# A change to a kernel

A Trainium2 kernel in raw Bass. Each change is traced through the code before it is run; then its result is given, and at the end why.

## The inputs

From the reference program:

~~~python
D_MODEL = 1024
BATCH = 1
SEQ = 2048
DEPTH = 1
CHUNK = 64
WINDOW = 128
WINDOW_CHUNKS = WINDOW // CHUNK
N_Q_HEADS = 8
N_KV_HEADS = 2
Q_PER_KV = N_Q_HEADS // N_KV_HEADS
HEAD_DIM = 64
ATTN_WIDTH = N_Q_HEADS * HEAD_DIM
KV_WIDTH = N_KV_HEADS * HEAD_DIM
SSM_WIDTH = D_MODEL // 2
SSM_GROUP = 16
SSM_GROUPS = SSM_WIDTH // SSM_GROUP
SSM_STATE = 64
DT_MIN = 1e-3
DT_MAX = 1e-1
N_BRANCHES = 2
IN_WIDTH = ATTN_WIDTH + 2 * KV_WIDTH + SSM_WIDTH + N_BRANCHES * D_MODEL
D_FF = 2816
CONV_WIDTH = 3
REL_BUCKETS = 32
REL_MAX_DIST = 128
RMS_EPS = 1e-6
NEG_INF = -1e30
kernel_name = "hybrid_swa_sink_s5_convffn_block"
~~~

The reference program's inputs, by name, type and shape:

~~~text
x: float32 [1, 2048, 1024]
w_in: float32 [1, 1024, 3328]
attn_sinks: float32 [1, 8]
w_attn_branch: float32 [1, 512, 1024]
lam_re: float32 [1, 32, 64]
lam_im: float32 [1, 32, 64]
log_dt: float32 [1, 32]
ssm_b_re: float32 [1, 32, 64, 16]
ssm_b_im: float32 [1, 32, 64, 16]
ssm_c_re: float32 [1, 32, 16, 64]
ssm_c_im: float32 [1, 32, 16, 64]
ssm_d: float32 [1, 512]
w_glu: float32 [1, 512, 512]
b_glu: float32 [1, 512]
w_ssm_branch: float32 [1, 512, 1024]
w_out: float32 [1, 1024, 1024]
rel_bias: float32 [32, 8]
norm_mix: float32 [1, 1024]
norm_ffn: float32 [1, 1024]
w_up: float32 [1, 1024, 5632]
conv_w: float32 [1, 3, 5632]
conv_b: float32 [1, 5632]
w_down: float32 [1, 2816, 1024]
norm_final: float32 [1024]
~~~

## The kernel

This version passes the check below. Parts that the changes do not touch are left out, as marked.

~~~python
from contextlib import ExitStack
import numpy as np
import concourse.bass as bass
from concourse import mybir
F32 = mybir.dt.float32
F32R = mybir.dt.float32r
I32 = mybir.dt.int32
BF16 = mybir.dt.bfloat16
ALU = mybir.AluOpType
ACT = mybir.ActivationFunctionType
AX = mybir.AxisListType
P = 128
SEQ, D = 2048, 1024
T = 1024
BLOCKS = SEQ // T
HALF = 512
TT = T // P
KD = D // P
HD, QH = 64, 8
CH = 64
SW, SG, SC, SS = 512, 32, 16, 64
STEP = 8
PAIRS = SG // 2
NCH = T // STEP
# ... lines 25 to 30 stand in the diff
U_GLU = N_IN
U_MERGE = U_GLU + N_GLU
U_OUT = U_MERGE + N_MERGE
U_FFN = U_OUT + N_OUT
UNITS = U_FFN + 4 * GROUPS + 2 * GROUPS
S_UNITS = U_OUT + 4 * GROUPS
TB_W, TB_T, TB_V, TB_C, TB_N = 0, 256, 512, 1024, 1280
K = 1024
ARENA = 212736
def rel_bucket(rel):
    nb, max_exact = 16, 8
    n = np.abs(rel)
    large = max_exact + (np.log(np.maximum(n, 1) / max_exact) / np.log(128 / max_exact)
# ... lines 44 to 51 stand in the diff
    with ExitStack() as ctx:
        base_t = ctx.enter_context(nc.sbuf_tensor("arena", [P, ARENA // 4], F32))
        base = nc.sbuf_base - ARENA
        assert base >= 0 and base_t is not None
        def at(name, kib, shape, dt=F32):
            return nc.alloc_sbuf_tensor_at(name, [P] + shape, dt, offset=base + int(kib * K))
        def sem(name):
            return ctx.enter_context(nc.semaphore(name))
        def wait(eng, s, v):
            if not isinstance(v, int) or v > 0:
                eng.wait_ge(s, v)
# ... lines 63 to 67 left out
        xin = at("xin", 96, [TT, D])
# ... lines 69 to 79 left out
        v_even = at("v_even", 152.5, [TT + 1, P])
# ... lines 81 to 89 left out
        tbl = [at(f"tbl{i}", 160 + 5 * i, [TB_N]) for i in range(3)]
        bias = at("bias", 170, [3, 4, P])
# ... lines 92 to 107 left out
        def keep(name, shape, dt=F32):
# ... lines 109 to 113 left out
        ident = keep("ident", [P])
        kprev = keep("kprev", [CH])
        vprev = keep("vprev", [P])
# ... lines 117 to 121 left out
        rho = keep("rho", [PAIRS])
# ... lines 123 to 128 left out
        rstd = keep("rstd", [TT])
# ... lines 130 to 136 left out
        den = [keep(f"den{i}", [8]) for i in range(2)]
        rec = [keep(f"rec{i}", [8]) for i in range(2)]
        junk = [keep(f"junk{i}", [D // 2]) for i in range(2)]
        ps = ctx.enter_context(nc.psum_tensor("ps", [P, 8, HALF], F32))
# ... lines 141 to 146 left out
        set_in = sem("setup_loaded")
        set_dve = sem("setup_dve")
# ... lines 149 to 155 stand in the diff
        tbl_in = [sem(f"table_loaded{i}") for i in range(3)]
        res_in = [sem(f"residual_loaded{i}") for i in range(4)]
# ... lines 158 to 162 left out
        xn_ready = sem("x_scaled")
# ... lines 164 to 169 left out
        kv_ready = sem("k_v_ready")
# ... lines 171 to 214 left out
        chain_v = sem("dve_order")
# ... lines 216 to 223 left out
        class Order:
            def __init__(self, s):
                self.sem, self.n, self.reg, self.per = s, 0, None, 0
# ... lines 227 to 229 left out
            def settle(self, eng):
                eng.wait_ge(self.sem, self.n if self.reg is None else self.reg * self.per + self.n)
            def link(self, eng, ins):
                self.mark(ins)
                self.settle(eng)
# ... lines 235 to 240 left out
        def three(out, lh, ll, rh, rl, first, last):
            nc.tensor.matmul(out, lh, rh, start=first, stop=False)
            nc.tensor.matmul(out, lh, rl, start=False, stop=False)
            return nc.tensor.matmul(out, ll, rh, start=False, stop=last)
        def f(ap):
# ... lines 246 to 281 stand in the diff
                wait(sp, raw_free[b], n)
                src = A["wu"][bass.ds(unit, 1)].rearrange("u p n -> (u p) n")
# ... lines 284 to 296 stand in the diff
        def _(pool):
            order = Order(chain_p)
            nc.gpsimd.memset(kprev[:, :], 0.0).then_inc(chain_p, 1)
            nc.gpsimd.memset(vprev[:, :], 0.0).then_inc(chain_p, 1)
            nc.gpsimd.memset(halo[:, :, :, :], 0.0).then_inc(chain_p, 1)
            nc.gpsimd.memset(carry[:, :, :], 0.0).then_inc(chain_p, 1)
            def split(n_slot, n_all, b, hi, lo):
                pool.wait_ge(raw_in[b], n_slot * 16 + 16)
                pool.sem_inc(apart, 1)
                nc.gpsimd.tensor_copy(hi, w_raw[b][:, :]).then_inc(hi_made, 1)
                pool.wait_ge(hi_made, n_all + 1)
                nc.gpsimd.tensor_tensor(lo, w_raw[b][:, :], f(hi), ALU.subtract).then_inc(w_ready, 1)
                pool.wait_ge(w_ready, n_all + 1)
                pool.sem_inc(raw_free[b], 1)
# ... lines 311 to 314 left out
            for blk in range(BLOCKS):
# ... lines 316 to 326 left out
                with pool.Fori(1, GROUPS) as g:
                    first = U_FFN + 4 - 6
# ... lines 329 to 340 left out
        def _(act):
            order = Order(chain_a)
            def copy(out, in_, s=None, n=1, **kw):
                ins = nc.scalar.activation(out, in_, kw.pop("func", ACT.Identity), **kw)
                if s is not None:
# ... lines 346 to 410 stand in the diff
                    wait(act, sq_done, blk * 24 + which * 8 + i - 1)
                    nc.scalar.activation(junk[i % 2][:, :].bitcast(BF16), tiles[:, i, :], ACT.Square,
                                         accum_out=ssq[:, i:i + 1]).then_inc(sq_done, 1)
            def root(blk, which, h):
                act.wait_ge(var_ready, blk * 6 + which * 2 + h + 1)
                copy(std[:, 4 * h:4 * h + 4], var[:, 4 * h:4 * h + 4], std_ready, 1, func=ACT.Sqrt)
            def transposed_hi(blk, which, h):
                for n in range(8 * h, 8 * h + 8):
# ... lines 419 to 435 stand in the diff
                squares(blk, 0, xin, 4, 8, x_here)
# ... lines 437 to 439 left out
                def proj_out(n):
                    u, h = n // 2, n % 2
                    cols = slice(h * HALF, (h + 1) * HALF)
                    dst = (qT[:, 8 * h:8 * h + 8, u, :] if u < 4 else kT[:, CH + h * HALF:CH + (h + 1) * HALF] if u == 4
                           else vT[:, cols] if u == 5 else uT[:, u - 6, cols])
                    act.wait_ge(*((s_used, blk * S_UNITS + u + 1) if h else (proj_done, blk * N_IN + u + 1)))
                    src = ps[:, h, :].rearrange("p (a q) -> p a q", q=CH) if u < 4 else ps[:, h, :]
                    copy(dst, src, proj_evac, 1)
# ... lines 448 to 456 stand in the diff
                    copy(v_odd[:, 4 * j:4 * j + 4, :], src)
                    copy(v_even[0:CH, 4 * j:4 * j + 4, :], src[0:CH])
                    order.mark(copy(v_even[CH:, 4 * j + 1:4 * j + 5, :], src[CH:]))
# ... lines 460 to 466 stand in the diff
                for i in range(TT + 2):
                    if 1 <= i <= TT:
# ... lines 469 to 471 left out
                        for q in range(8):
                            nc.scalar.activation(logit[b][:, q, :], logit[b][:, q, :], ACT.Exp,
                                                 bias=nmx[b][:, q:q + 1], accum_out=sum8[b][:, q:q + 1])
# ... lines 475 to 479 left out
                    if 1 <= i <= TT:
                        act.wait_ge(tp_done, blk * TT + j + 1)
                        if blk * TT + j >= 2:
# ... lines 483 to 488 stand in the diff
                act.wait_ge(logits_read, (blk + 1) * TT)
                act.dma_start(tbl[2][:, :], A["tables"][2]).then_inc(tbl_in[2], 16)
                for n in range(PAIRS + 3):
# ... lines 492 to 496 left out
                    if n >= 3:
                        m = n - 3
                        act.wait_ge(y_done, blk * PAIRS + m + 1)
                        if m + 3 < PAIRS:
                            act.wait_ge(h_ready, blk * PAIRS + m + 1)
                            act.dma_start(tbl[m % 3][:, :], A["tables"][m + 3]).then_inc(tbl_in[m % 3], 16)
# ... lines 503 to 546 left out
                def up_out(g, n):
# ... lines 548 to 555 left out
                    act.sem_inc(apart_a, 1)
# ... lines 557 to 584 left out
                per = 9
# ... lines 586 to 591 left out
                act.dma_start(gfin[:, :], bc(A["norm_final"], [P, D])).then_inc(gfin_in, 16)
                added = lambda i: act.wait_ge(dn_evac, blk * 16 * GROUPS + 16 * (GROUPS - 1) + 2 * i + 6)
                squares(blk, 2, xres, 0, 4, added)
# ... lines 595 to 601 stand in the diff
                for i in range(TT):
# ... lines 603 to 605 left out
        def _(dve):
            v = nc.vector
            order = Order(chain_v)
            def link(ins):
                order.link(dve, ins)
            tt, ts, stt = v.tensor_tensor, v.tensor_scalar, v.scalar_tensor_tensor
# ... lines 612 to 620 stand in the diff
                x = sm["t2"][:, :]
                link(ts(k, x, 1.4426950408889634, MAGIC, ALU.mult, ALU.add))
                link(ts(k, k, -MAGIC, -126.0, ALU.add, ALU.max))
                link(stt(r, k, -0.693145751953125, x, ALU.mult, ALU.add))
                link(stt(r, k, -1.4286068203094172e-06, r, ALU.mult, ALU.add))
                link(ts(e, r, 1.0 / 5040, 1.0 / 720, ALU.mult, ALU.add))
                for c in (1.0 / 120, 1.0 / 24, 1.0 / 6, 0.5, 1.0, 1.0):
                    link(tt(e, e, r, ALU.mult))
# ... lines 629 to 719 stand in the diff
                order.mark(v.tensor_scalar(var[:, c], ssq[:, c], 1.0 / D, EPS, ALU.mult, ALU.add))
                order.settle(dve)
                dve.sem_inc(var_ready, 1)
                dve.wait_ge(std_ready, blk * 6 + which * 2 + h + 1)
                link(v.reciprocal(rstd[:, c], std[:, c]))
                link(tt(nt1[:, c], rstd[:, c], rstd[:, c], ALU.mult))
                link(tt(nt2[:, c], nt1[:, c], var[:, c], ALU.mult))
                link(ts(nt1[:, c], nt2[:, c], -0.5, 1.5, ALU.mult, ALU.add))
                link(tt(rstd[:, c], rstd[:, c], nt1[:, c], ALU.mult))
                for i in range(4 * h, 4 * h + 4):
                    emit(i)
            def transposed_lo(blk, which, h):
                for n in range(8 * h, 8 * h + 8):
                    k = n % 8
                    cols = slice(h * HALF, (h + 1) * HALF)
# ... lines 735 to 745 stand in the diff
                        b = m % 2
                        dve.wait_ge(exp_done, blk * TT + m + 1)
                        link(tt(den[b][:, :], sum8[b][:, :], esk[b][:, :], ALU.add))
# ... lines 749 to 751 left out
                    if i >= 2:
# ... lines 753 to 755 left out
                        tt(attn_lo[:, :, cols].rearrange("p j (a q) -> p j a q", a=2),
                           ps[:, 2 + m % 2, :].rearrange("p (a j q) -> p j a q", a=2, j=4),
                           f(attn_hi[:, :, cols]).rearrange("p j (a q) -> p j a q", a=2), ALU.subtract).then_inc(attn_ready, 1)
                    if i < TT:
                        b = i % 2
                        dve.wait_ge(qk_done, blk * TT + i + 1)
# ... lines 762 to 768 stand in the diff
                        dve.wait_ge(logits_read, blk * TT + i + 1)
# ... lines 770 to 773 left out
                        tt(dif[b][:, :], sk, mx8[b][:, :], ALU.subtract).then_inc(max_ready, 1)
                for n in range(PAIRS):
                    b = n % 3
                    dve.wait_ge(tbl_in[b], table_count(blk, n))
# ... lines 778 to 784 left out
                    rot, t1, t2, sc, h = s_rot[b], s_tmp[b], s_tmp2[b], s_scan[b], s_h[b]
                    tt(t1[:, :, :], sin, cosr, ALU.mult)
                    tt(t2[:, :, :], sin, sinr, ALU.mult).then_inc(sin_read, 1)
# ... lines 788 to 802 left out
                    tt(h[:, 1, 1:NCH + 1], t1[:, 1, :], t2[:, 0, :], ALU.add).then_inc(h_ready, 1)
                    dve.wait_ge(h_ready, blk * PAIRS + n + 1)
                    v.tensor_copy(carry[:, n, :], h[:, :, NCH]).then_inc(carry_saved, 1)
# ... lines 806 to 872 left out
                def down_add(g, r):
# ... lines 874 to 879 left out
                    tt(x, x, ps[:, 4 + r % 4, :], ALU.add).then_inc(dn_evac, 1)
# ... lines 881 to 905 left out
                def final(i):
                    if i == 0:
                        dve.wait_ge(gfin_in, 16 * (blk + 1))
                    stt(xres[:, i, :], xres[:, i, :], rstd[:, i:i + 1], gfin[:, :], ALU.mult, ALU.mult).then_inc(o_ready, 1)
                for h in range(2):
                    for r in range(8 * h, 8 * h + 8):
                        down_add(GROUPS - 1, r)
                    norm_scale(blk, 2, h, final)
# ... lines 914 to 947 stand in the diff
                    if k == 0:
                        pe.wait_ge(xn_ready, blk * 16 + which * 8 + 4 * h + 4)
                    if n >= 4:
                        pe.wait_ge(act_ready, blk * 40 + which * 24 + n - 3)
                    for q in range(4):
                        src = xn2[:, q, k * P:(k + 1) * P] if which and h == 0 else xin[:, 4 * h + q, k * P:(k + 1) * P]
# ... lines 954 to 961 left out
            for blk in range(BLOCKS):
# ... lines 963 to 1007 left out
                def pv(i):
# ... lines 1009 to 1011 left out
                    for par in range(2):
                        for g in range(2):
                            vv = (v_even, v_odd)[par][:, i, CH * g:CH * g + CH]
# ... lines 1015 to 1020 stand in the diff
                        proj(12 + i)
# ... lines 1022 to 1028 left out
                for s in range(STEP):
                    if s >= 2:
                        pe.wait_ge(ustep_ready, blk * STEP + s - 1)
                    for q in range(4):
                        src = uT[:, q, :].rearrange("p (n t) -> p t n", t=STEP)[:, s, :]
                        ins = nc.tensor.transpose(ps[:, s % 2, q * P:(q + 1) * P], src, ident[:, :])
                    ins.then_inc(utr_done, 1)
                pe.wait_ge(ustep_ready, (blk + 1) * STEP)
                pe.wait_ge(attn_ready, (blk + 1) * TT)
                for n in range(PAIRS + 3):
# ... lines 1039 to 1045 left out
                    if 1 <= n <= PAIRS:
# ... lines 1047 to 1049 left out
                        pe.wait_ge(tbl_in[b], table_count(blk, m))
# ... lines 1051 to 1161 left out
def lay_out(x, w_in, attn_sinks, w_attn_branch, lam_re, lam_im, log_dt, ssm_b_re, ssm_b_im, ssm_c_re, ssm_c_im,
# ... lines 1163 to 1168 left out
    heads = [h for j in range(4) for h in (j, 4 + j)]
# ... lines 1170 to 1176 left out
    units.append(np.stack([ga, gb, ab], axis=1))
# ... lines 1178 to 1190 left out
    onehot, eye = shape_constants()
    ins = {
        "x": np.asarray(x)[0], "wu": wu, "rel_bias": rel_bias, "sinks": sinks,
        "lam_re": pairs(np.asarray(lam_re)[0]), "lam_im": pairs(np.asarray(lam_im)[0]),
        "log_dt": pairs(np.repeat(np.asarray(log_dt)[0][:, None], SS, axis=1)),
        "b_re": pairs(np.asarray(ssm_b_re)[0]), "b_im": pairs(np.asarray(ssm_b_im)[0]),
        "c_re": pairs(np.asarray(ssm_c_re)[0].transpose(0, 2, 1)), "c_im": pairs(np.asarray(ssm_c_im)[0].transpose(0, 2, 1)),
# ... lines 1198 to 1202 left out
    return {k: np.ascontiguousarray(v) for k, v in ins.items()}
def program(nc, arrays):
# ... lines 1205 to 1211 stand in the diff
    from concourse.bass_utils import run_bass_kernel_spmd
    nc = bacc.Bacc("TRN2", target_bir_lowering=False, num_devices=1)
    arrays = lay_out(**{k: np.asarray(v) for k, v in inputs.items()})
# ... lines 1215 to 1217 left out
~~~

## The check

Each version is built for the chip and then run in the instruction-level simulator with its race detector on. The run must end, and the outputs must be finite and agree with the reference within bounds. A version can fail by a data race, a semaphore race, a deadlock, NaN or inf, wrong values, a read of memory that it has not written, or a refusal by the build. The simulator fills memory that was never written with NaN and refuses most reads of bytes that still belong to an earlier tile.

## Change 1, to the kernel above

~~~diff
--- before.py
+++ after.py
@@ -25,6 +25,7 @@
 FF = 2816
 FT = FF // P
 GROUPS = FT // 2
+NREL = 3 * CH - 1
 EPS = 1e-6
 MASKED = -1e30
 N_IN, N_GLU, N_MERGE, N_OUT = 10, 2, 3 * KD, KD
@@ -44,8 +45,8 @@
                          * (nb - max_exact)).astype(np.int32)
     return (rel > 0).astype(np.int32) * nb + np.where(n < max_exact, n, np.minimum(large, nb - 1))
 def shape_constants():
-    rel = np.arange(2 * CH)[None, :] - CH - np.arange(CH)[:, None]
-    onehot = (rel_bucket(rel).reshape(1, -1) == np.arange(32)[:, None]).astype(np.float32)
+    rel = np.arange(NREL) - (2 * CH - 1)
+    onehot = (rel_bucket(rel)[None, :] == np.arange(32)[:, None]).astype(np.float32)
     eye = np.eye(P, dtype=np.float32)
     return onehot, eye
 def build(nc, A):
@@ -149,7 +150,10 @@
         set_act = sem("setup_act")
         set_pe = sem("setup_pe")
         set_evac = sem("setup_evacuated")
+        s5_in = sem("s5_inputs_loaded")
         set_zero = sem("tables_zeroed")
+        bias_st = sem("bias_table_stored")
+        v_st = sem("state_output_tables_stored")
         set_out = sem("tables_stored")
         x_in = [sem(f"x_loaded{i}") for i in range(4)]
         bias_in = sem("bias_loaded")
@@ -246,36 +250,42 @@
             return ap.bitcast(F32)
         def bc(ap, shape):
             return ap.to_broadcast(shape)
-        off = [0.0]
-        def tmp(name, shape, dt=F32):
-            t = at("set_" + name, off[0], shape, dt)
-            off[0] += (int(np.prod(shape)) * 4 + 31) // 32 * 32 / K
-            assert off[0] <= 176
-            return t
-        onehot = tmp("onehot", [CH * 2 * CH])
-        natb = tmp("natb", [CH * 2 * CH])
-        relb = tmp("relb", [QH])
-        masked = tmp("masked", [CH])
-        zeros = tmp("zeros", [768])
-        lamr, lami, ldt = (tmp(n, [PAIRS]) for n in ("lamr", "lami", "ldt"))
-        bre, bim, cre, cim = (tmp(n, [PAIRS, SC]) for n in ("bre", "bim", "cre", "cim"))
-        bbr, bbi = (tmp(n, [PAIRS, SC]) for n in ("bbr", "bbi"))
-        dskip = tmp("dskip", [SG, SC])
-        sm = {n: tmp(n, [PAIRS]) for n in ("dt", "lrdt", "mag", "th", "k", "r", "half", "sn", "sh", "cs", "abr", "abi",
-                                           "nr", "den", "rden", "cfr", "cfi", "t1", "t2", "e", "pw", "q1r", "q1i",
-                                           "q2r", "q2i")}
-        e2 = tmp("e2", [PAIRS], I32)
-        pwr, pwi = (tmp(n, [PAIRS, STEP + 1]) for n in ("pwr", "pwi"))
-        rvr, rvi = (tmp(n, [PAIRS, STEP]) for n in ("rvr", "rvi"))
-        cpr, cpi = (tmp(n, [PAIRS, STEP + 1, SC]) for n in ("cpr", "cpi"))
-        wsr, wsi = (tmp(n, [PAIRS, STEP, SC]) for n in ("wsr", "wsi"))
-        wt = tmp("wt", [PAIRS, 2, P])
-        kmat = tmp("kmat", [PAIRS, 2, P])
-        tcs = at("set_tcs", 0, [PAIRS, 2, NCH])
-        t_a, t_b = (tmp(n, [PAIRS * (STEP + 1) * SC]) for n in ("t_a", "t_b"))
-        N_SET_IN = 20
-        N_SET_OUT = 1 + 4 + 2 * STEP + 1 + 20
+        def place(first, *named):
+            out = []
+            for name, shape in named:
+                out.append(at("set_" + name, first, shape))
+                first += (int(np.prod(shape)) * 4 + 31) // 32 * 32 / K
+            return out
+        per, vec, powers = [PAIRS], [PAIRS, SC], [PAIRS, STEP + 1]
+        tcs, = place(64, ("tcs", [PAIRS, 2, NCH]))
+        wt, = place(64, ("wt", [PAIRS, 2, P]))
+        t_a, t_b = place(80, ("t_a", [PAIRS * STEP * SC]), ("t_b", [PAIRS * STEP * SC]))
+        kmat, = place(80, ("kmat", [PAIRS, 2, P]))
+        wsr, wsi = place(96, ("wsr", [PAIRS, STEP, SC]), ("wsi", [PAIRS, STEP, SC]))
+        cpr, bbr, bbi = place(116, ("cpr", [PAIRS, STEP + 1, SC]), ("bbr", vec), ("bbi", vec))
+        bre, bim, cre, cim = place(148.5, ("bre", vec), ("bim", vec), ("cre", vec), ("cim", vec))
+        pwr, pwi, rvr, rvi, lamr, lami, ldt = place(
+            152.5, ("pwr", powers), ("pwi", powers), ("rvr", [PAIRS, STEP]), ("rvi", [PAIRS, STEP]),
+            ("lamr", per), ("lami", per), ("ldt", per))
+        short = ("dt", "lrdt", "mag", "th", "k", "r", "half", "sh", "abr", "abi", "nr", "den", "rden", "cfr", "cfi", "e")
+        sm = dict(zip(short, place(155, *((n, per) for n in short))))
+        e2 = at("set_e2", 156, per, I32)
+        long_ = ("sn", "cs", "t1", "t2", "q1r", "q1i", "q2r", "q2i")
+        sm.update(zip(long_, place(157, *((n, per) for n in long_))))
+        dskip, = place(157.5, ("dskip", [SG, SC]))
+        cpi, = place(160, ("cpi", [PAIRS, STEP + 1, SC]))
+        onehot, relb = place(169, ("onehot", [NREL]), ("relb", [QH]))
+        natb, = place(170, ("natb", [NREL]))
+        zeros, = place(172, ("zeros", [768]))
+        N_SET_IN = 12
+        N_S5_IN = 7
+        N_SET_OUT = 1 + 2 * STEP + 1
         block = ctx.enter_context(nc.Block())
+        xs = A["x"].rearrange("(n p) d -> p n d", p=P)
+        def load_x(eng, blk):
+            for j in range(4):
+                eng.dma_start(xin[:, 2 * j:2 * j + 2, :],
+                              xs[:, blk * TT + 2 * j:blk * TT + 2 * j + 2, :]).then_inc(x_in[j], 16)
         @block.sync
         def _(sp):
             def load(n, b, unit):
@@ -284,13 +294,19 @@
                 sp.dma_start(w_raw[b][:, :], src).then_inc(raw_in[b], 16)
             for blk in range(BLOCKS):
                 if blk == 0:
+                    load_x(sp, 0)
                     load(0, 0, 0)
                     load(0, 1, 1)
+                    sp.wait_ge(set_dve, 1)
+                    sp.dma_start(A["tables"][:, :, TB_T:TB_C].rearrange("g p n -> p g n"),
+                                 bc(zeros[:, :].unsqueeze(1), [P, PAIRS, 768])).then_inc(set_zero, 16)
                 first = 1 if blk == 0 else 0
                 with sp.Fori(first, UNITS // 2) as i:
                     for b in range(2):
                         load(i + blk * (UNITS // 2), b, i * 2 + b)
             sp.wait_ge(set_zero, 16)
+            sp.wait_ge(bias_st, 16)
+            sp.wait_ge(v_st, 16 * 4)
             sp.wait_ge(set_out, 16 * N_SET_OUT)
             sp.wait_ge(out_st, 16 * TT * BLOCKS)
         @block.gpsimd
@@ -346,65 +362,69 @@
                     ins.then_inc(s, n)
                 return ins
             act.sem_inc(mg_sig, 2)
+            s5_loads = [(lamr[:, :], A["lam_re"]), (lami[:, :], A["lam_im"]), (ldt[:, :], A["log_dt"]),
+                        (bre[:, :, :], A["b_re"]), (bim[:, :, :], A["b_im"]), (cre[:, :, :], A["c_re"]), (cim[:, :, :], A["c_im"])]
             loads = [(ident[:, :], A["eye"]), (onehot[0:32, :], A["onehot"]), (relb[0:32, :], A["rel_bias"]),
-                     (lamr[:, :], A["lam_re"]), (lami[:, :], A["lam_im"]), (ldt[:, :], A["log_dt"]),
-                     (bre[:, :, :], A["b_re"]), (bim[:, :, :], A["b_im"]), (cre[:, :, :], A["c_re"]), (cim[:, :, :], A["c_im"]),
                      (dskip[0:SC, :, :], A["ssm_d"]), (gain[:, 0, :], A["norm_mix"]), (gain[:, 1, :], A["norm_ffn"]),
                      (bglu[:, :], A["b_glu"]), (convp[:, :, :, :], A["conv"]), (sink[:, 0, 0, :], A["sinks"][:, 0:2]),
                      (sink[:, 0, 1, :], A["sinks"][:, 0:2]), (sink[:, 1, 0, :], A["sinks"][:, 2:4]),
                      (sink[:, 1, 1, :], A["sinks"][:, 2:4])]
+            for o, i in s5_loads:
+                act.dma_start(o, i).then_inc(s5_in, 16)
             for o, i in loads:
                 act.dma_start(o, i).then_inc(set_in, 16)
-            assert len(loads) == N_SET_IN - 1
-            act.wait_ge(set_dve, 1)
-            act.dma_start(A["tables"][:, :, TB_T:TB_C].rearrange("g p n -> p g n"),
-                          bc(zeros[:, :].unsqueeze(1), [P, PAIRS, 768])).then_inc(set_zero, 16)
-            for j in range(4):
-                act.wait_ge(set_pe, j + 1)
-                copy(natb[0:QH, j * 2048:(j + 1) * 2048], ps[0:QH, 4 * (j % 2):4 * (j % 2) + 4, :].rearrange("p a n -> p (a n)"),
-                     set_evac, 1)
-            act.wait_ge(set_evac, 4)
-            nat = natb[0:QH, :].rearrange("h (q k) -> h q k", q=CH)
-            scr = A["bias_scr"].rearrange("v p (g k) -> v p g k", g=4)
-            for gp in range(4):
-                src = nat[2 * gp:2 * gp + 2]
-                dst = scr[:, :, gp, :]
-                def put(v, lo, s):
-                    act.dma_start(dst[v, :, lo:lo + s.shape[2]].rearrange("(h q) k -> h q k", h=2), s).then_inc(set_out, 16)
-                put(2, 0, src)
-                put(1, 0, src[:, :, CH:])
-                put(1, CH, src[:, :, :CH])
-                put(0, 0, src[:, :, CH:])
-                act.dma_start(dst[0, :, CH:], masked[:, :]).then_inc(set_out, 16)
+            assert len(s5_loads) == N_S5_IN and len(loads) == N_SET_IN
+            act.wait_ge(set_pe, 1)
+            copy(natb[0:QH, :], ps[0:QH, 3, 0:NREL], set_evac, 1)
+            act.wait_ge(set_evac, 1)
+            act.dma_start(A["bias_scr"], bc(natb[0:QH, :].unsqueeze(1), [QH, CH, NREL])).then_inc(bias_st, 16)
             act.wait_ge(set_dve, 2)
             copy(sm["sn"][:, :], sm["r"][:, :], func=ACT.Sin)
             copy(sm["sh"][:, :], sm["half"][:, :], set_act, 1, func=ACT.Sin)
-            for j in range(8):
-                act.wait_ge(set_pe, 4 + j + 1)
-                copy(wt[:, 2 * j:2 * j + 2].rearrange("p a b n -> p (a b n)"), ps[:, j % 4, :], set_evac, 1)
-            for j in range(4):
-                act.wait_ge(set_pe, 12 + j + 1)
+            def load_bias(blk):
+                heads = A["bias_scr"].rearrange("(g h) q r -> h g (q r)", h=2)
+                act.wait_ge(bias_st, 16)
+                act.wait_ge(set_zero, 16)
+                for hp in range(2):
+                    src = heads[hp][:, CH - 1:CH - 1 + CH * (NREL - 1)].rearrange("g (q r) -> q g r", q=CH)
+                    rows = slice(CH * hp, CH * hp + CH)
+                    act.dma_start(bias[rows, 2, :, :], src[:, :, 0:2 * CH]).then_inc(bias_in, 16)
+                    act.dma_start(bias[rows, 1, :, 0:CH], src[:, :, CH:2 * CH]).then_inc(bias_in, 16)
+                    act.dma_start(bias[rows, 1, :, CH:], src[:, :, 0:CH]).then_inc(bias_in, 16)
+                    if blk == 0:
+                        act.dma_start(bias[rows, 0, :, 0:CH], src[:, :, CH:2 * CH]).then_inc(bias_in, 16)
+            def store_phases():
+                act.wait_ge(set_dve, 3)
+                act.dma_start(A["tables"][:, :, TB_C:TB_N].rearrange("g p n -> p g n"),
+                              tcs[:, :, :, :].rearrange("p a b n -> p a (b n)")).then_inc(set_out, 16)
+            def store_state_output():
+                act.wait_ge(set_dve, 4)
+                act.wait_ge(set_zero, 16)
                 for g in range(2):
-                    copy(kmat[0:SC, 4 * j:4 * j + 4, g, :], ps[0:SC, 4 + 2 * (j % 2) + g, :].rearrange("p (a n) -> p a n", a=4),
-                         set_evac if g else None)
-            act.wait_ge(set_evac, 16)
-            act.dma_start(A["tables"][:, :, TB_W:TB_T].rearrange("g p n -> p g n"),
-                          wt[:, :, :, :].rearrange("p a b n -> p a (b n)")).then_inc(set_out, 16)
-            act.wait_ge(set_dve, 4)
-            act.wait_ge(set_zero, 16)
-            act.dma_start(A["tables"][:, :, TB_C:TB_N].rearrange("g p n -> p g n"),
-                          tcs[:, :, :, :].rearrange("p a b n -> p a (b n)")).then_inc(set_out, 16)
-            for g in range(2):
-                rows = slice(SS * g, SS * g + SS)
-                for ri, cp in enumerate((cpr, cpi)):
-                    lo = TB_V + ri * 256 + g * P
-                    act.dma_start(A["tables"][:, rows, lo:lo + P].rearrange("g p n -> p g n"),
-                                  cp[rows, :, 1:, :].rearrange("p a t c -> p a (t c)")).then_inc(set_out, 16)
-                for s in range(STEP):
-                    lo = TB_T + g * P + s * SC
-                    act.dma_start(A["tables"][:, s * SC:(s + 1) * SC, lo:TB_T + g * P + P].rearrange("g p n -> p g n"),
-                                  kmat[0:SC, :, g, 0:P - s * SC]).then_inc(set_out, 16)
-            act.wait_ge(set_out, 16 * N_SET_OUT)
+                    rows = slice(SS * g, SS * g + SS)
+                    for ri, cp in enumerate((cpr, cpi)):
+                        lo = TB_V + ri * 256 + g * P
+                        act.dma_start(A["tables"][:, rows, lo:lo + P].rearrange("g p n -> p g n"),
+                                      cp[rows, :, 1:, :].rearrange("p a t c -> p a (t c)")).then_inc(v_st, 16)
+            def s5_tables():
+                act.wait_ge(set_out, 16)
+                for j in range(8):
+                    act.wait_ge(set_pe, 1 + j + 1)
+                    copy(wt[:, 2 * j:2 * j + 2].rearrange("p a b n -> p (a b n)"), ps[:, j % 4, :], set_evac, 1)
+                for j in range(4):
+                    act.wait_ge(set_pe, 9 + j + 1)
+                    for g in range(2):
+                        copy(kmat[0:SC, 4 * j:4 * j + 4, g, :], ps[0:SC, 4 + 2 * (j % 2) + g, :].rearrange("p (a n) -> p a n", a=4),
+                             set_evac if g else None)
+                act.wait_ge(set_evac, 13)
+                act.dma_start(A["tables"][:, :, TB_W:TB_T].rearrange("g p n -> p g n"),
+                              wt[:, :, :, :].rearrange("p a b n -> p a (b n)")).then_inc(set_out, 16)
+                act.wait_ge(set_dve, 5)
+                for g in range(2):
+                    for s in range(STEP):
+                        lo = TB_T + g * P + s * SC
+                        act.dma_start(A["tables"][:, s * SC:(s + 1) * SC, lo:TB_T + g * P + P].rearrange("g p n -> p g n"),
+                                      kmat[0:SC, :, g, 0:P - s * SC]).then_inc(set_out, 16)
             def squares(blk, which, tiles, lo, hi, src_wait):
                 for i in range(lo, hi):
                     src_wait(i)
@@ -419,17 +439,7 @@
                     k = n % 8
                     act.wait_ge(tr_done, blk * 32 + which * 16 + n + 1)
                     copy(act_hi[:, k, h * HALF:(h + 1) * HALF], ps[:, 4 + n % 4, :], hi_done, 1, scale=gain[:, which, k:k + 1])
-            def load_x(blk):
-                for j in range(4):
-                    act.dma_start(xin[:, 2 * j:2 * j + 2, :],
-                                  xs[:, blk * TT + 2 * j:blk * TT + 2 * j + 2, :]).then_inc(x_in[j], 16)
-            xs = A["x"].rearrange("(n p) d -> p n d", p=P)
-            load_x(0)
             for blk in range(BLOCKS):
-                act.dma_start(bias[:, 0, :, :], A["bias_scr"][blk].rearrange("p (g k) -> p g k", g=4)).then_inc(bias_in, 16)
-                act.dma_start(bias[:, 1:3, :, :], A["bias_scr"][1:3].rearrange("v p (g k) -> p v g k", g=4)).then_inc(bias_in, 16)
-                for j in range(2):
-                    act.dma_start(tbl[j][:, :], A["tables"][j]).then_inc(tbl_in[j], 16)
                 x_here = lambda i: act.wait_ge(x_in[i // 2], 16 * (blk + 1))
                 squares(blk, 0, xin, 0, 4, x_here)
                 root(blk, 0, 0)
@@ -448,9 +458,15 @@
                 if blk == 0:
                     act.wait_ge(chain_p, 4)
                 copy(kT[:, 0:CH], kprev[:, :])
-                copy(v_even[CH:, 0, :], vprev[CH:, :])
                 for n in range(12):
                     proj_out(n)
+                    if n == 7:
+                        load_bias(blk)
+                        if blk == 0:
+                            store_phases()
+                if blk == 0:
+                    store_state_output()
+                copy(v_even[CH:, 0, :], vprev[CH:, :])
                 for j in range(2):
                     act.wait_ge(vtr_done, blk * 2 + j + 1)
                     src = ps[:, 6 + j, :].rearrange("p (t n) -> p t n", t=4)
@@ -460,7 +476,11 @@
                 order.settle(act)
                 copy(kprev[:, :], kT[:, T:T + CH])
                 copy(vprev[CH:, :], v_even[CH:, TT, :], kv_ready, 1)
+                if blk == 0:
+                    s5_tables()
                 def attn_out_hi(i):
+                    if blk == 0 and i == 0:
+                        act.wait_ge(set_out, 16 * N_SET_OUT)
                     act.wait_ge(pv_done, blk * TT + i + 1)
                     src = ps[:, 2 + i % 2, :].rearrange("p (a j q) -> p j a q", a=2, j=4)
                     copy(attn_hi[:, :, i * P:(i + 1) * P].rearrange("p j (a q) -> p j a q", a=2), src, ah_done, 1)
@@ -483,6 +503,9 @@
                             act.wait_ge(pv_done, blk * TT + j - 1)
                         copy(probT[j % 2][:, :, :].rearrange("p a n -> p (a n)"),
                              ps[:, 6:8, :].rearrange("p a n -> p (a n)"), pt_ready, 1)
+                act.wait_ge(v_st, 16 * 4)
+                for j in range(2):
+                    act.dma_start(tbl[j][:, :], A["tables"][j]).then_inc(tbl_in[j], 16)
                 for s in range(STEP):
                     act.wait_ge(utr_done, blk * STEP + s + 1)
                     copy(ustep[:, :, s, :], ps[:, s % 2, :].rearrange("p (g c) -> p g c", g=SG), ustep_ready, 1)
@@ -595,7 +618,7 @@
                 root(blk, 2, 0)
                 act.wait_ge(d_free, (blk + 1) * (GROUPS + 1))
                 if blk + 1 < BLOCKS:
-                    load_x(blk + 1)
+                    load_x(act, blk + 1)
                 squares(blk, 2, xres, 4, 8, added)
                 root(blk, 2, 1)
                 outs = A["out"].rearrange("(n p) d -> n p d", p=P)
@@ -612,9 +635,8 @@
             MAGIC = 12582912.0
             dve.sem_inc(mg_evac, 1)
             dve.sem_inc(dn_evac, 4)
-            v.memset(masked[:, :], MASKED)
             v.memset(zeros[:, :], 0.0).then_inc(set_dve, 1)
-            dve.wait_ge(set_in, 16 * (N_SET_IN - 1))
+            dve.wait_ge(s5_in, 16 * N_S5_IN)
             def exp_of(out, x):
                 k, r, e = sm["k"][:, :], sm["t1"][:, :], sm["e"][:, :]
                 link(ts(sm["t2"][:, :], x, -87.0, 88.0, ALU.max, ALU.min))
@@ -629,91 +651,6 @@
                     link(ts(e, e, c, None, ALU.add))
                 link(ts(e2[:, :], k, 127.0, 8388608.0, ALU.add, ALU.mult))
                 link(tt(out, e, e2[:, :].bitcast(F32), ALU.mult))
-            s = {n: t[:, :] for n, t in sm.items()}
-            exp_of(s["dt"], ldt[:, :])
-            link(tt(s["lrdt"], lamr[:, :], s["dt"], ALU.mult))
-            exp_of(s["mag"], s["lrdt"])
-            link(tt(s["th"], lami[:, :], s["dt"], ALU.mult))
-            link(ts(s["k"], s["th"], 1.0 / (2 * np.pi), MAGIC, ALU.mult, ALU.add))
-            link(ts(s["k"], s["k"], -MAGIC, None, ALU.add))
-            c1 = 6.28125
-            c2 = float(np.float32(np.round((2 * np.pi - c1) * 2 ** 20) / 2 ** 20))
-            c3 = float(2 * np.pi - c1 - c2)
-            link(stt(s["r"], s["k"], -c1, s["th"], ALU.mult, ALU.add))
-            link(stt(s["r"], s["k"], -c2, s["r"], ALU.mult, ALU.add))
-            link(stt(s["r"], s["k"], -c3, s["r"], ALU.mult, ALU.add))
-            link(ts(s["r"], s["r"], -3.1415925, 3.1415925, ALU.max, ALU.min))
-            v.tensor_scalar(s["half"], s["r"], 0.5, None, ALU.mult).then_inc(set_dve, 1)
-            dve.wait_ge(set_act, 1)
-            link(tt(s["cs"], s["sh"], s["sh"], ALU.mult))
-            link(ts(s["cs"], s["cs"], -2.0, 1.0, ALU.mult, ALU.add))
-            link(tt(s["abr"], s["mag"], s["cs"], ALU.mult))
-            link(tt(s["abi"], s["mag"], s["sn"], ALU.mult))
-            link(ts(s["nr"], s["abr"], -1.0, None, ALU.add))
-            link(tt(s["t1"], lamr[:, :], lamr[:, :], ALU.mult))
-            link(tt(s["t2"], lami[:, :], lami[:, :], ALU.mult))
-            link(tt(s["den"], s["t1"], s["t2"], ALU.add))
-            link(v.reciprocal(s["rden"], s["den"]))
-            def cmul(outr, outi, ar, ai, br_, bi_, t1, t2, conj=False):
-                link(tt(t1, ar, br_, ALU.mult))
-                link(tt(t2, ai, bi_, ALU.mult))
-                link(tt(outr, t1, t2, ALU.add if conj else ALU.subtract))
-                link(tt(t1, ar, bi_, ALU.mult))
-                link(tt(t2, ai, br_, ALU.mult))
-                link(tt(outi, t1, t2, ALU.subtract if conj else ALU.add))
-            cmul(s["cfr"], s["cfi"], lamr[:, :], lami[:, :], s["nr"], s["abi"], s["t1"], s["t2"], conj=True)
-            link(tt(s["cfr"], s["cfr"], s["rden"], ALU.mult))
-            link(tt(s["cfi"], s["cfi"], s["rden"], ALU.mult))
-            w3 = [P, PAIRS, SC]
-            ta3 = t_a[:, 0:PAIRS * SC].rearrange("p (a c) -> p a c", a=PAIRS)
-            tb3 = t_b[:, 0:PAIRS * SC].rearrange("p (a c) -> p a c", a=PAIRS)
-            cmul(bbr[:, :, :], bbi[:, :, :], bc(sm["cfr"][:, :].unsqueeze(2), w3), bc(sm["cfi"][:, :].unsqueeze(2), w3),
-                 bre[:, :, :], bim[:, :, :], ta3, tb3)
-            link(v.memset(pwr[:, :, 0], 1.0))
-            link(v.memset(pwi[:, :, 0], 0.0))
-            for t in range(1, STEP + 1):
-                cmul(pwr[:, :, t], pwi[:, :, t], pwr[:, :, t - 1], pwi[:, :, t - 1], s["abr"], s["abi"], s["t1"], s["t2"])
-            for t in range(STEP):
-                link(v.tensor_copy(rvr[:, :, t], pwr[:, :, STEP - 1 - t]))
-                link(v.tensor_copy(rvi[:, :, t], pwi[:, :, STEP - 1 - t]))
-            def outer(outr, outi, pr, pi, xr, xi, n, negate):
-                w4 = [P, PAIRS, n, SC]
-                ta = t_a[:, 0:PAIRS * n * SC].rearrange("p (a t c) -> p a t c", a=PAIRS, t=n)
-                tb = t_b[:, 0:PAIRS * n * SC].rearrange("p (a t c) -> p a t c", a=PAIRS, t=n)
-                pr4, pi4 = (bc(q.unsqueeze(3), w4) for q in (pr, pi))
-                xr4, xi4 = (bc(q.unsqueeze(2), w4) for q in (xr, xi))
-                cmul(outr, outi, pr4, pi4, xr4, xi4, ta, tb)
-                if negate:
-                    flat = outi.rearrange("p a t c -> p (a t c)")
-                    link(ts(flat, flat, -1.0, None, ALU.mult))
-            outer(wsr[:, :, :, :], wsi[:, :, :, :], rvr[:, :, :], rvi[:, :, :], bbr[:, :, :], bbi[:, :, :], STEP, False)
-            outer(cpr[:, :, :, :], cpi[:, :, :, :], pwr[:, :, :], pwi[:, :, :], cre[:, :, :], cim[:, :, :], STEP + 1, True)
-            dve.sem_inc(set_dve, 1)
-            link(tt(s["t1"], s["mag"], s["mag"], ALU.mult))
-            link(tt(s["t1"], s["t1"], s["t1"], ALU.mult))
-            link(tt(rho[:, :], s["t1"], s["t1"], ALU.mult))
-            src = (s["cs"], s["sn"])
-            for j in range(3):
-                dst = (s["q1r"], s["q1i"]) if j % 2 == 0 else (s["q2r"], s["q2i"])
-                cmul(dst[0], dst[1], src[0], src[1], src[0], src[1], s["t1"], s["t2"])
-                src = dst
-            qr, qi = src
-            link(v.tensor_copy(tcs[:, :, 0, 0], qr))
-            link(v.tensor_copy(tcs[:, :, 1, 0], qi))
-            n = 1
-            while n < NCH:
-                wn = [P, PAIRS, n]
-                ta = t_a[:, 0:PAIRS * n].rearrange("p (a c) -> p a c", a=PAIRS)
-                tb = t_b[:, 0:PAIRS * n].rearrange("p (a c) -> p a c", a=PAIRS)
-                cmul(tcs[:, :, 0, n:2 * n], tcs[:, :, 1, n:2 * n], tcs[:, :, 0, 0:n], tcs[:, :, 1, 0:n],
-                     bc(tcs[:, :, 0, n - 1:n], wn), bc(tcs[:, :, 1, n - 1:n], wn), ta, tb)
-                n *= 2
-            dg = dskip[0:SC, :, :]
-            dm = t_a[0:SC, 0:SG * SC].rearrange("p (g c) -> p g c", g=SG)
-            link(tt(dm, dg, bc(ident[0:SC, 0:SC].unsqueeze(1), [SC, SG, SC]), ALU.mult))
-            dve.wait_ge(set_evac, 16)
-            km = kmat[0:SC, :, :, 0:SC].rearrange("p a g c -> p (a g) c")
-            v.tensor_tensor(km, km, dm, ALU.add).then_inc(set_dve, 1)
             def norm_scale(blk, which, h, emit):
                 c = slice(4 * h, 4 * h + 4)
                 dve.wait_ge(sq_done, blk * 24 + which * 8 + 4 * h + 4)
@@ -735,11 +672,108 @@
                     dve.wait_ge(hi_done, blk * 40 + which * 24 + n + 1)
                     stt(act_lo[:, k, cols], ps[:, 4 + n % 4, :], gain[:, which, k:k + 1], f(act_hi[:, k, cols]),
                         ALU.mult, ALU.subtract).then_inc(act_ready, 1)
+            def norm_x(blk, h):
+                norm_scale(blk, 0, h, lambda i: ts(xin[:, i, :], xin[:, i, :], rstd[:, i:i + 1], None, ALU.mult).then_inc(xn_ready, 1))
+            s = {n: t[:, :] for n, t in sm.items()}
+            exp_of(s["dt"], ldt[:, :])
+            link(tt(s["lrdt"], lamr[:, :], s["dt"], ALU.mult))
+            exp_of(s["mag"], s["lrdt"])
+            link(tt(s["th"], lami[:, :], s["dt"], ALU.mult))
+            link(ts(s["k"], s["th"], 1.0 / (2 * np.pi), MAGIC, ALU.mult, ALU.add))
+            link(ts(s["k"], s["k"], -MAGIC, None, ALU.add))
+            c1 = 6.28125
+            c2 = float(np.float32(np.round((2 * np.pi - c1) * 2 ** 20) / 2 ** 20))
+            c3 = float(2 * np.pi - c1 - c2)
+            link(stt(s["r"], s["k"], -c1, s["th"], ALU.mult, ALU.add))
+            link(stt(s["r"], s["k"], -c2, s["r"], ALU.mult, ALU.add))
+            link(stt(s["r"], s["k"], -c3, s["r"], ALU.mult, ALU.add))
+            link(ts(s["r"], s["r"], -3.1415925, 3.1415925, ALU.max, ALU.min))
+            v.tensor_scalar(s["half"], s["r"], 0.5, None, ALU.mult).then_inc(set_dve, 1)
+            dve.wait_ge(set_in, 16 * N_SET_IN)
+            norm_x(0, 0)
+            dve.wait_ge(set_act, 1)
+            link(tt(s["cs"], s["sh"], s["sh"], ALU.mult))
+            link(ts(s["cs"], s["cs"], -2.0, 1.0, ALU.mult, ALU.add))
+            link(tt(s["abr"], s["mag"], s["cs"], ALU.mult))
+            link(tt(s["abi"], s["mag"], s["sn"], ALU.mult))
+            link(ts(s["nr"], s["abr"], -1.0, None, ALU.add))
+            link(tt(s["t1"], lamr[:, :], lamr[:, :], ALU.mult))
+            link(tt(s["t2"], lami[:, :], lami[:, :], ALU.mult))
+            link(tt(s["den"], s["t1"], s["t2"], ALU.add))
+            link(v.reciprocal(s["rden"], s["den"]))
+            def cmul(outr, outi, ar, ai, br_, bi_, t1, t2, conj=False):
+                link(tt(t1, ar, br_, ALU.mult))
+                link(tt(t2, ai, bi_, ALU.mult))
+                link(tt(outr, t1, t2, ALU.add if conj else ALU.subtract))
+                link(tt(t1, ar, bi_, ALU.mult))
+                link(tt(t2, ai, br_, ALU.mult))
+                link(tt(outi, t1, t2, ALU.subtract if conj else ALU.add))
+            cmul(s["cfr"], s["cfi"], lamr[:, :], lami[:, :], s["nr"], s["abi"], s["t1"], s["t2"], conj=True)
+            link(tt(s["cfr"], s["cfr"], s["rden"], ALU.mult))
+            link(tt(s["cfi"], s["cfi"], s["rden"], ALU.mult))
+            transposed_lo(0, 0, 0)
+            norm_x(0, 1)
+            transposed_lo(0, 0, 1)
+            link(tt(s["t1"], s["mag"], s["mag"], ALU.mult))
+            link(tt(s["t1"], s["t1"], s["t1"], ALU.mult))
+            link(tt(rho[:, :], s["t1"], s["t1"], ALU.mult))
+            src = (s["cs"], s["sn"])
+            for j in range(3):
+                dst = (s["q1r"], s["q1i"]) if j % 2 == 0 else (s["q2r"], s["q2i"])
+                cmul(dst[0], dst[1], src[0], src[1], src[0], src[1], s["t1"], s["t2"])
+                src = dst
+            qr, qi = src
+            link(v.tensor_copy(tcs[:, :, 0, 0], qr))
+            link(v.tensor_copy(tcs[:, :, 1, 0], qi))
+            n = 1
+            while n < NCH:
+                wn = [P, PAIRS, n]
+                ta = t_a[:, 0:PAIRS * n].rearrange("p (a c) -> p a c", a=PAIRS)
+                tb = t_b[:, 0:PAIRS * n].rearrange("p (a c) -> p a c", a=PAIRS)
+                cmul(tcs[:, :, 0, n:2 * n], tcs[:, :, 1, n:2 * n], tcs[:, :, 0, 0:n], tcs[:, :, 1, 0:n],
+                     bc(tcs[:, :, 0, n - 1:n], wn), bc(tcs[:, :, 1, n - 1:n], wn), ta, tb)
+                n *= 2
+            dve.sem_inc(set_dve, 1)
+            w3 = [P, PAIRS, SC]
+            ta3 = t_a[:, 0:PAIRS * SC].rearrange("p (a c) -> p a c", a=PAIRS)
+            tb3 = t_b[:, 0:PAIRS * SC].rearrange("p (a c) -> p a c", a=PAIRS)
+            cmul(bbr[:, :, :], bbi[:, :, :], bc(sm["cfr"][:, :].unsqueeze(2), w3), bc(sm["cfi"][:, :].unsqueeze(2), w3),
+                 bre[:, :, :], bim[:, :, :], ta3, tb3)
+            link(v.memset(pwr[:, :, 0], 1.0))
+            link(v.memset(pwi[:, :, 0], 0.0))
+            for t in range(1, STEP + 1):
+                cmul(pwr[:, :, t], pwi[:, :, t], pwr[:, :, t - 1], pwi[:, :, t - 1], s["abr"], s["abi"], s["t1"], s["t2"])
+            for t in range(STEP):
+                link(v.tensor_copy(rvr[:, :, t], pwr[:, :, STEP - 1 - t]))
+                link(v.tensor_copy(rvi[:, :, t], pwi[:, :, STEP - 1 - t]))
+            def outer(outr, outi, pr, pi, xr, xi, n, negate):
+                w4 = [P, PAIRS, n, SC]
+                ta = t_a[:, 0:PAIRS * n * SC].rearrange("p (a t c) -> p a t c", a=PAIRS, t=n)
+                tb = t_b[:, 0:PAIRS * n * SC].rearrange("p (a t c) -> p a t c", a=PAIRS, t=n)
+                pr4, pi4 = (bc(q.unsqueeze(3), w4) for q in (pr, pi))
+                xr4, xi4 = (bc(q.unsqueeze(2), w4) for q in (xr, xi))
+                cmul(outr, outi, pr4, pi4, xr4, xi4, ta, tb)
+                if negate:
+                    link(ts(outi, outi, -1.0, None, ALU.mult))
+            outer(wsr[:, :, :, :], wsi[:, :, :, :], rvr[:, :, :], rvi[:, :, :], bbr[:, :, :], bbi[:, :, :], STEP, False)
+            link(v.tensor_copy(cpr[:, :, 0, :], cre[:, :, :]))
+            link(ts(cpi[:, :, 0, :], cim[:, :, :], -1.0, None, ALU.mult))
+            outer(cpr[:, :, 1:, :], cpi[:, :, 1:, :], pwr[:, :, 1:], pwi[:, :, 1:], cre[:, :, :], cim[:, :, :], STEP, True)
+            dve.sem_inc(set_dve, 1)
+            dg = dskip[0:SC, :, :]
+            link(tt(dg, dg, bc(ident[0:SC, 0:SC].unsqueeze(1), [SC, SG, SC]), ALU.mult))
+            dve.wait_ge(set_evac, 13)
+            km = kmat[0:SC, :, :, 0:SC].rearrange("p a g c -> p (a g) c")
+            v.tensor_tensor(km, km, dg, ALU.add).then_inc(set_dve, 1)
             for blk in range(BLOCKS):
-                for h in range(2):
-                    norm_scale(blk, 0, h, lambda i: ts(xin[:, i, :], xin[:, i, :], rstd[:, i:i + 1], None, ALU.mult).then_inc(xn_ready, 1))
-                    transposed_lo(blk, 0, h)
-                dve.wait_ge(bias_in, 32 * (blk + 1))
+                if blk:
+                    for h in range(2):
+                        norm_x(blk, h)
+                        transposed_lo(blk, 0, h)
+                dve.wait_ge(bias_in, 16 * (8 + 6 * blk))
+                if blk == 0:
+                    link(v.memset(bias[:, 0, :, CH:], MASKED))
+                    dve.wait_ge(v_st, 16 * 4)
                 for i in range(TT + 2):
                     if 1 <= i <= TT:
                         m = i - 1
@@ -762,7 +796,7 @@
                         wait(dve, tp_done, blk * TT + i - 1 if i >= 2 else blk * TT)
                         for g in range(2):
                             for par in range(2):
-                                sel = bias[:, (0 if i == 0 else 1) if par == 0 else 2, 2 * g:2 * g + 2, :].rearrange("p a k -> p (a k)")
+                                sel = bias[:, (0 if blk == i == 0 else 1) if par == 0 else 2, 2 * g:2 * g + 2, :].rearrange("p a k -> p (a k)")
                                 ins = stt(logit[b][:, 4 * g + 2 * par:4 * g + 2 * par + 2, :].rearrange("p a k -> p (a k)"),
                                           ps[:, 4 + g, par * 256:(par + 1) * 256], HD ** -0.5, sel, ALU.mult, ALU.add)
                         ins.then_inc(logits_read, 1)
@@ -914,34 +948,31 @@
         @block.tensor
         def _(pe):
             mm = nc.tensor.matmul
-            pe.wait_ge(set_in, 16 * (N_SET_IN - 1))
-            for j in range(4):
-                if j >= 2:
-                    pe.wait_ge(set_evac, j - 1)
-                for q in range(4):
-                    c = (4 * j + q) * HALF
-                    ins = mm(ps[0:QH, 4 * (j % 2) + q, :], relb[0:32, :], onehot[0:32, c:c + HALF], start=True, stop=True)
-                ins.then_inc(set_pe, 1)
-            pe.wait_ge(set_dve, 3)
-            pe.wait_ge(set_evac, 4)
-            for j in range(8):
-                if j >= 4:
-                    pe.wait_ge(set_evac, 4 + j - 3)
-                for q in range(4):
-                    w = (wsr, wsi)[q % 2][:, 2 * j + q // 2].rearrange("p t c -> p (t c)")
-                    ins = nc.tensor.transpose(ps[:, j % 4, q * P:(q + 1) * P], w, ident[:, :])
-                ins.then_inc(set_pe, 1)
-            for j in range(4):
-                if j >= 2:
-                    pe.wait_ge(set_evac, 12 + j - 1)
-                for g in range(2):
-                    rows = slice(SS * g, SS * g + SS)
+            pe.wait_ge(set_in, 16 * N_SET_IN)
+            mm(ps[0:QH, 3, 0:NREL], relb[0:32, :], onehot[0:32, :], start=True, stop=True).then_inc(set_pe, 1)
+            def s5_products():
+                pe.wait_ge(set_dve, 4)
+                pe.wait_ge(set_evac, 1)
+                for j in range(8):
+                    if j >= 4:
+                        pe.wait_ge(set_evac, 1 + j - 3)
                     for q in range(4):
-                        p = 4 * j + q
-                        o = ps[0:SC, 4 + 2 * (j % 2) + g, q * P:(q + 1) * P]
-                        mm(o, bbr[rows, p, :], cpr[rows, p, 0:STEP, :].rearrange("p t c -> p (t c)"), start=True, stop=False)
-                        ins = mm(o, bbi[rows, p, :], cpi[rows, p, 0:STEP, :].rearrange("p t c -> p (t c)"), start=False, stop=True)
-                ins.then_inc(set_pe, 1)
+                        w = (wsr, wsi)[q % 2][:, 2 * j + q // 2].rearrange("p t c -> p (t c)")
+                        ins = nc.tensor.transpose(ps[:, j % 4, q * P:(q + 1) * P], w, ident[:, :])
+                    ins.then_inc(set_pe, 1)
+                pe.wait_ge(kv_ready, 1)
+                for j in range(4):
+                    if j >= 2:
+                        pe.wait_ge(set_evac, 9 + j - 1)
+                    for g in range(2):
+                        rows = slice(SS * g, SS * g + SS)
+                        for q in range(4):
+                            p = 4 * j + q
+                            o = ps[0:SC, 4 + 2 * (j % 2) + g, q * P:(q + 1) * P]
+                            mm(o, bbr[rows, p, :], cpr[rows, p, 0:STEP, :].rearrange("p t c -> p (t c)"), start=True, stop=False)
+                            ins = mm(o, bbi[rows, p, :], cpi[rows, p, 0:STEP, :].rearrange("p t c -> p (t c)"), start=False, stop=True)
+                    ins.then_inc(set_pe, 1)
+                pe.wait_ge(set_evac, 13)
             def transposes(blk, which, h):
                 for n in range(8 * h, 8 * h + 8):
                     k = n % 8
@@ -1015,6 +1046,8 @@
                             rhs = probT[i % 2][:, 4 * g + 2 * par:4 * g + 2 * par + 2, :].rearrange("p a n -> p (a n)")
                             ins = mm(ps[CH * g:CH * g + CH, 2 + i % 2, par * 256:(par + 1) * 256], vv, rhs, start=True, stop=True)
                     ins.then_inc(pv_done, 1)
+                if blk == 0:
+                    s5_products()
                 pe.wait_ge(kv_ready, blk + 1)
                 for i in range(TT + 2):
                     if i < TT:
@@ -1205,7 +1238,7 @@
     A = {n: nc.dram_tensor(f"in_{n}", list(arrays[n].shape), F32, kind="ExternalInput").ap() for n in INPUTS}
     A["out"] = nc.dram_tensor("out_0", [SEQ, D], F32, kind="ExternalOutput").ap()
     A["tables"] = nc.dram_tensor("tables", [PAIRS, P, TB_N], F32, kind="Internal").ap()
-    A["bias_scr"] = nc.dram_tensor("bias_scr", [3, P, 4 * P], F32, kind="Internal").ap()
+    A["bias_scr"] = nc.dram_tensor("bias_scr", [QH, CH, NREL], F32, kind="Internal").ap()
     build(nc, A)
 def kernel(**inputs):
     import concourse.bacc as bacc
~~~

### Trace

1. Hunks in order.
   - `NREL` = 191, and `shape_constants` gives onehot [32,191].
   - New semaphores `s5_in`, `bias_st`, `v_st`.
   - Set-up buffers move from a private area to fixed offsets 64 to 175 KiB; `load_x` becomes shared.
   - SP issues x for block 0 and the zero fill; its tail waits on the new `bias_st` and `v_st`.
   - ACT: split loads, one bias copy from bank 3, helpers `load_bias`, `store_phases`, `store_state_output`, `s5_tables`. The `tbl` loads move behind attention, and the `vprev` copy moves behind the state store.
   - DVE: S5 set-up is interleaved with block 0's norm; bias waits and the `sel` index change.
   - PE: one bias matmul, plus `s5_products` (banks 0 to 7) before attention.
   - DRAM `bias_scr` becomes [8,64,191].

2. Load counts. `s5_loads` has 7 entries and `N_S5_IN = 7`. `loads` has ident, onehot, relb, dskip, two gains, bglu, convp and four sinks: 12 = `N_SET_IN`. DVE and PE wait for the full 16·12. ACT reads `gain` only after `set_pe` 1, which follows PE's `set_in` wait.

3. Bias values. Old: rel = k−64−q. New: entry r holds r−127, so r = k+63−q is needed. The flat slice starts at 63 and is cut into rows of 190: element q·190+k+63 = q·191+(k+63−q). For q=0,k=0 it is r=63; q=63,k=0 gives r=0; q=0,k=127 gives r=190. The end 63+64·190 = 12223 lies inside 12224. Head = 2g+h from `"(g h) q r -> h g (q r)"`, as the old `nat[2 * gp:2 * gp + 2]`. Variant 2 is natural, variant 1 swapped, variant 0 own keys plus `MASKED`. These match the old puts. Block 1 formerly read `bias_scr[1]` into slot 0; now `0 if blk == i == 0 else 1` picks slot 1. The values agree.

4. Bias counts. Block 0 issues 4 DMAs per hp, 8 in all; block 1 issues 3 per hp, 6. `16 * (8 + 6 * blk)` gives 128 and 224, all the increments issued by then. The Trainium skill on DMA says only the full count means all data landed; no partial count is waited on. The masked columns are disjoint from the DMA columns, and the memset is linked.

5. Does bias overwrite something live? Bias is 170–176 KiB; natb 170–170.75, zeros 172–175. `load_bias` waits `bias_st` 16 and `set_zero` 16, so both source reads have ended. The memset follows `bias_in`, hence follows these too. `tbl[2]` (170–175) is loaded only after `logits_read`. Block 1's bias load comes later in ACT's stream than before.

6. Byte overlaps, x region. xin is 96–128. wsr and wsi each take 16·8·16·4 = 8 KiB: 96–112. cpr takes 9 KiB: 116–125, then bbr, bbi to 127. Could DVE write them while PE transposes xin? They are written after `transposed_lo(0, 0, 1)`, whose last wait needs `hi_done`, which follows `tr_done`. ACT's square reads ended before `sq_done` let the norm proceed. Ordered.

7. v region. v_even is 152.5–157. pwr, pwi, rvr, rvi and the lam vectors end near 154.8; 16 short vectors fill 155–156; e2 is at 156; long ones 157–157.5; dskip 157.5–159.5. `copy(v_even[CH:, 0, :], vprev[CH:, :])` now follows `store_state_output`, which waits `set_dve` 4, after the last read of pwr and cre. The v_odd copies follow too. Where vT, v_odd, qT and attn buffers lie is in left-out lines, so an overlap of bre (148.5–152.5) with vT cannot be excluded from print; nothing printed shows one.

8. Reuse inside set-up. tcs and wt share 64–80: `s5_tables` begins with `act.wait_ge(set_out, 16)`, when the phase store is the only DMA issued on it. kmat over t_a/t_b at 80–96: written after `set_pe` 10, which follows `set_dve` 4, DVE's last use of t_a. t_a needs 16·8·16 = 2048 elements in `outer`, which is its size; the tcs loop needs at most 16·64 = 1024. cpi 160–169 ends exactly where onehot begins.

9. cpr/cpi index 0 are now copies: power 0 is 1, so cre and −cim. `outer` fills 1 to 8. `ts(outi, outi, ...)` has three free dims, like the existing `cmul` operands. Values and shapes hold.

10. Semaphore values. `set_dve`: memset 1, half 2, tcs 3, outer 4, kmat 5. Each `dve.sem_inc` follows a link that settles. `set_pe`: 1, then 8 to 9, then 4 to 13. `set_evac`: 1, 9, 13. PE j=4 waits 2 (first wt copy), j=7 waits 5; product j=2 waits 10, j=3 waits 11. `N_SET_OUT` = 18: phases, wt, 16 kmat stores. `v_st` gets 4.

11. PSUM. The bias matmul uses bank 3, copied before `set_evac` 1, which `s5_products` awaits. Its transposes take banks 0–3; could projections 10 and 11 still be there? PE's v transposes read vT, which those evacuations produce, so PE needs `proj_evac` before them (that wait is left out). Banks 4–7 are written after `pe.wait_ge(kv_ready, 1)`, past the copies from 6 and 7. The final wait for 13 frees 0–7 before `qk` and `pv`.

12. Deadlock. ACT: `set_pe` 1 needs only loads; `set_dve` 2 needs `s5_in`; the Sin results free DVE's `set_act`. DVE's first norm needs squares, which ACT issues after Sin; x comes from SP without waits. ACT at n=7 waits `set_dve` 3, reached after `transposed_lo(0, 0, 1)`, whose ACT part precedes the projections. `set_dve` 4 needs DVE alone. PE then stops at j=4 until ACT reaches `s5_tables`; ACT gets there through `vtr_done`, issued by PE earlier. DVE's `set_evac` 13 and ACT's `set_dve` 5 follow. DVE's `v_st` wait is met by issued stores. No cycle.

13. Table readers. `tbl[0]`, `tbl[1]` load after attention: ACT has by then waited `set_out` 288 (`attn_out_hi(0)`) and `v_st` 64, and `set_zero` earlier. The kmat and V stores overlie the zeroed DRAM only after `set_zero`. Per-buffer `tbl_in` order is unchanged, so `table_count` still fits.

14. Do attention buffers meet set-up data? cpr and cpi are read by the v stores (DVE waits `v_st`) and by PE before `qk_done`; kmat and wt stores end before the first attn_hi write, and attn_lo follows `ah_done`.

15. Weighing: counts, values and visible overlaps all close. The riskiest new access is wsr/cpr over xin, closed by the `hi_done` wait in `transposed_lo`; what remains is unseen placement of vT and neighbours. A pass is forecast; a data race would be the next guess.

Verdict before the run: it passes the check (chance of passing: 77 in 100).

### Result

The version passed the check.

## Why change 1 passed

A near version failed with a data race:

~~~text
RaceCondition: Single-core race (core 0)
WRITE(set_pwr_186) without proper synchronization with prior op WRITE(v_even_70) which is Activation instruction #51, but this WRITE is only synchronized with Activation instructions through #49.
Prior Instruction I-765 : ACT Activation out=[dt.float32@v_even_70_set+73728:[[1152, 64], [1, 128]]] in=[dt.float32@vprev_140_set+8192:[[128, 64], [1, 128]], 0, 1, 0] func=ActivationFunctionType.Identity 
Current Instruction I-2893 : DVE Memset wait:S[dve_order]>=148 out=[dt.float32@set_pwr_186_set:[[144, 128], [9, 16]]] mode=Const constant=1065353216  update:S[dve_order]++1
~~~

From that version to this one:

~~~diff
--- before.py
+++ after.py
@@ -459,5 +459,4 @@
                     act.wait_ge(chain_p, 4)
                 copy(kT[:, 0:CH], kprev[:, :])
-                copy(v_even[CH:, 0, :], vprev[CH:, :])
                 for n in range(12):
                     proj_out(n)
@@ -468,4 +467,5 @@
                 if blk == 0:
                     store_state_output()
+                copy(v_even[CH:, 0, :], vprev[CH:, :])
                 for j in range(2):
                     act.wait_ge(vtr_done, blk * 2 + j + 1)
~~~

The place that broke in the near version is the overlay of S5 set-up on `v_even`, now that this set-up runs inside block 0. The printed offsets put both `v_even` and `pwr` at 152.5 KiB: `v_even` runs to 157 and `pwr` takes the first 576 bytes. `copy(v_even[CH:, 0, :], vprev[CH:, :])` writes 512 bytes from that same start, in partitions 64 to 127.

DVE writes `pwr` late, by `link(v.memset(pwr[:, :, 0], 1.0))`, after block 0's norm and the phase tables. Its last printed wait on ACT before that is `hi_done` in `transposed_lo`.

The near version issued the copy before `for n in range(12):`. Its message names exactly this pair: the memset of `set_pwr` against ACT instruction #51 writing `v_even`, with DVE synchronized only through #49. A copy issued after those `hi_done` increments is covered by no printed DVE wait ahead of the memset.

Here the copy stands behind `store_state_output()`, whose first line is `act.wait_ge(set_dve, 4)`. The fourth increment follows `outer(cpr...)`, the last reader of `pwr` and `cre` (`rvr` was last read by the earlier `outer(wsr...)`), and each `link` settles. So every `pwr` access is over before ACT writes `v_even`. The rule, from the message, is that two engines' accesses to the same bytes, at least one of them a write, need a semaphore path between them.

The simulator pass settles nothing about the chip.

The trace in hindsight. Step 7 decided it: it quoted the moved `vprev` copy, gave both ranges and named `set_dve` 4. Step 15 ranked `wsr`/`cpr` over `xin` as riskier; the near run shows that the `v_even` overlay was the place that broke.

One false statement, in step 1: "move from a private area". The old `tmp` also called `at`, from arena offset 0 with `assert off[0] <= 176`, so set-up shared the arena before too. Step 7 is also loose: 148.5–152.5 is the range of `bre`, `bim`, `cre` and `cim` together, and `bre` alone ends at 149.5.

Recounted and right: 12 and 7 loads, 128 and 224 for `bias_in`, 13 for `set_evac`, 18 stores, and flat end 12223 of 12224.

Step 7 (place of `vT`), step 11 (`proj_evac` wait), step 12 (`vtr_done` on PE) and step 14 (attention buffers) rested on left-out lines; the pass settles those doubts for the simulator only.

To carry over. When set-up scratch is laid over a buffer of the main loop and its computation is delayed into that loop, check each early write to the buffer, small halo copies included, for a wait that follows the scratch's last read.
